# A change to a kernel

A Trainium2 kernel in raw Bass. Each change is traced through the code before it is run; then its result is given, and at the end why.

## The inputs

From the reference program:

~~~python
D_MODEL = 1024
BATCH = 1
SEQ = 512
DEPTH = 1
SB_HEADS = 8
SB_HEAD_DIM = 64
SB_WIDTH = SB_HEADS * SB_HEAD_DIM
SB_BLOCK = 128
GLA_HEADS = 4
GLA_DK = 64
GLA_DV = 128
GLA_KW = GLA_HEADS * GLA_DK
GLA_VW = GLA_HEADS * GLA_DV
GLA_RANK = 16
GLA_TAU = 16.0
GLA_CHUNK = 64
D_FF = 2816
CONV_WIDTH = 3
EPS = 1e-6
IN_SIZES = (SB_WIDTH, SB_WIDTH, SB_WIDTH,
            GLA_KW, GLA_KW, GLA_VW, GLA_VW,
            GLA_RANK,
            D_MODEL, D_MODEL)
IN_TOTAL = sum(IN_SIZES)
DEPTH_2 = 2
N_MIXERS = 2
N_A_LAYERS = (DEPTH_2 + 1) // 2
N_B_LAYERS = DEPTH_2 // 2
CHUNK = 128
GATE_WIDTH = D_MODEL
GATE_GROUPS = 8
GATE_GROUP_DIM = GATE_WIDTH // GATE_GROUPS
WINDOW_DILATIONS = ((128, 1), (512, 4), (2048, 16))
N_DIL_GROUPS = len(WINDOW_DILATIONS)
ATT_HEADS = 8
HEAD_DIM = 64
ATT_WIDTH = ATT_HEADS * HEAD_DIM
N_BUCKETS = 32
MAX_EXACT = N_BUCKETS // 2
REL_MAX_DISTANCE = max(w for w, _ in WINDOW_DILATIONS)
D_FF_2 = 4 * D_MODEL
NEG_INF = -1e30
def setup_inputs(seed=0):
    out = dict(first_inputs(seed))
    for name, value in second_inputs(seed + 1).items():
        if name != "x":
            out[name + "_2"] = value
    return out
def setup_inputs(seed=0):
    import zlib
    import numpy as np
    out = dict(_drawn_inputs(seed))
    spreads = {}
    factors = {'b_gate': 8.0,
     'b_alpha': 2.968,
     'gla_norm_g': 6.777,
     'norm_ffn_g': 3.176,
     'conv_b': 8.0,
     'a_ln_g_2': 2.889,
     'a_ln_b_2': 7.053}
    for name, (base, spread) in spreads.items():
        noise = np.random.default_rng([zlib.crc32(name.encode()), seed]).standard_normal(out[name].shape)
        drawn = base * np.exp(spread * noise) if base else spread * noise
        out[name] = __import__('jax').numpy.asarray(drawn.astype(out[name].dtype))
    for name, factor in factors.items():
        out[name] = (out[name] * factor).astype(out[name].dtype)
    return out
~~~

## The kernel

This version passes the check below. Parts that the changes do not touch are left out, as marked.

~~~python
import math
from contextlib import ExitStack
import numpy as np
import concourse.bass as bass
from concourse import mybir
F32 = mybir.dt.float32
F32R = mybir.dt.float32r
ALU = mybir.AluOpType
ACT = mybir.ActivationFunctionType
AX = mybir.AxisListType.X
P = 128
T = 512
# ... lines 13 to 15 left out
NT = T // P
# ... lines 17 to 19 left out
SLOTS = 4
LOOK = SLOTS - 1
UT = 8
DH = 64
VG = 128
GCH = 64
# ... lines 26 to 65 left out
R0 = {}
# ... lines 67 to 69 left out
    R0[_name] = _n
# ... lines 71 to 84 left out
START_HALVES = slice(0, UT * P // 2), slice(UT * P // 2, UT * P)
# ... lines 86 to 93 left out
CGU_BANKS = (6, 7)
SPATIAL_BEHIND = {3: (0,), 4: (1, 2), 5: (3, 4), 6: (5, 6), 7: (7,)}
CO = {0: 0, 1: 512, 3: 896, 2: 1024}
# ... lines 97 to 103 stand in the diff
LOGITS_AT, TURN_AT, SUMS_AT = {}, {}, {}
V_TURN_AT, V_SPLIT_AT = {}, {}
RESCALE_AT, WEIGHTS_AT = {}, {}
for _p in range(4):
    _d, _l = TICKS * (9 * _p + 6) - 1, TICKS * (9 * _p + 9)
    for _s in range(4):
        _n = 8 * _p + _s
        LOGITS_AT[_d + 3 * _s], TURN_AT[_d + 3 * _s + 2], SUMS_AT[_d + 3 * _s + 5] = _n, _n, _n
        _n += 4
        if _p < 3:
            LOGITS_AT[_l + 5 * _s + 1], TURN_AT[_l + 5 * _s + 3], SUMS_AT[_l + 5 * _s + 5] = _n, _n, _n
        else:
            LOGITS_AT[_l + (-2, -1, 1, 2)[_s]], TURN_AT[_l + (0, 1, 3, 4)[_s]], SUMS_AT[_l + 2 + _s] = _n, _n, _n
    for _o in range(3):
        _k = TICKS * (9 * _p + 3 * (_o + 1))
        V_TURN_AT[_k + (1 if _k < TICKS * DIL_UNITS else 0)] = 3 * _p + _o
        V_SPLIT_AT[_k + (2 if _k < TICKS * DIL_UNITS else 0)] = 3 * _p + _o
    RESCALE_AT[_l + (18 if _p < 3 else 4)] = _p
    WEIGHTS_AT[_l + (19 if _p < 3 else 5)] = _p
PAIRED = STEPS - 4
MULTIPLIED_AT = {}
for _t, _n in LOGITS_AT.items():
    if _n >= PAIRED:
# ... lines 127 to 133 stand in the diff
OUT_LO_AT = {149: 0, 150: 1}
PART_BANKS = {4: 7, 5: 3, 6: 4, 7: 5}
LAST_PARTS = (0, 1, 4, 5, 2, 6, 3, 7)
# ... lines 137 to 141 left out
LAST_TICK = TICKS * DIL_UNITS + KD + 1
HEAD_ROWS = slice(0, 64), slice(64, 128)
def step_of(n):
    return n // 8, n // 4 % 2, n % 4
def at(base, i=None, step=0):
    return base if i is None else i * step + base
class Chain:
    def __init__(self, eng, sem):
        self.eng, self.sem, self.n, self.i, self.step = eng, sem, 0, None, 0
    def __call__(self, ins):
        self.n += 1
        ins.then_inc(self.sem, 1)
        self.eng.wait_ge(self.sem, at(self.n, self.i, self.step))
# ... lines 155 to 161 left out
def build(nc, wst, gaw, xT, prm, cst, wup, wsT, bs, rb, onehot, fdram, out):
    es = ExitStack()
    with es:
        def sb(name, shape, dt=F32, st=es):
            return st.enter_context(nc.sbuf_tensor(name, shape, dt))
        def sem(name):
            return es.enter_context(nc.semaphore(name))
# ... lines 169 to 176 left out
        ident, ones = con[:, 0, :], con[:, 1, :]
# ... lines 178 to 188 left out
        PS = es.enter_context(nc.psum_tensor("ps", [P, 8 * T], F32))
        def bank(b, n=1):
            return PS[:, b * T:(b + n) * T]
# ... lines 192 to 235 left out
        with ExitStack() as m:
# ... lines 237 to 240 left out
            vt = sb("vt", [P, NT, D], F32, m)
            vr = sb("vr", [P, 2, NT, D], F32R, m)
# ... lines 243 to 246 left out
            st6 = sb("st6", [P, NT, 2, 6], F32, m)
            mv = sb("mv", [P, NT, 4], F32, m)
        with ExitStack() as m:
            mh = sb("mh", [P, 2, 16, T], F32R, m)
# ... lines 251 to 266 stand in the diff
            bias_b = sb("bias_b", [P, 4, LOGIT], F32, m)
            dp = sb("dp", [P, 2, 2, 256], F32, m)
            dpt = sb("dpt", [P, 2, 2, 512], F32R, m)
            fsb = dp[0:8, :, :, :].rearrange("p a b c -> p (a b c)")
            with ExitStack() as m2:
                ohs = sb("ohs", [97, 24 + 4 * 256], F32, m2)
            ohr = dpt[0:97, 0, :, :].rearrange("p a c -> p (a c)")
            rbr = dpt[0:97, 1, 0, 0:P]
            oro = sb("oro", [P, 2, T], F32R, m)
            orr = [oro, orm[:, 0, :, :], orm[:, 1, :, :], dqk[:, 1, 0:2, :]]
        def ga_weights(k=None):
            both = whi[:, SLOTS - 1, :].rearrange("p (k c) -> p k c", c=P)
            return both if k is None else both[:, k, :]
# ... lines 280 to 303 left out
        def half_cols(half):
            return slice(half * T // 2, (half + 1) * T // 2)
        def half_bank(half):
            return bank((A0["down11"] + KD - 1 + half) % 2)[:, 0:T // 2]
        def half_tiles(half):
            return range(half * NT // 2, (half + 1) * NT // 2)
        def mixed_halves(g):
            return bank(2 + 2 * (g % 2), 2).rearrange("p (t h c) -> p t h c", h=2, c=P)
        def out_pair(j):
            return orr[j][:, 0, :], orr[j][:, 1, :]
        def step_bank(n):
            return bank(4 + n % 2).rearrange("p (x c) -> p x c", x=2)
        def logit_half(n):
# ... lines 317 to 334 stand in the diff
        s_hi = sem("unit_hi_done")
        s_split = sem("unit_split_done")
        s_unit = sem("unit_multiplied")
# ... lines 338 to 361 left out
        s_r = sem("operand_split_done")
# ... lines 363 to 423 left out
        s_bmm = sem("bias_rows_multiplied")
        s_bdv = sem("bias_rows_copied")
        s_dqk = sem("dilated_qk_split")
# ... lines 427 to 445 stand in the diff
        s_perm = sem("dilated_rows_permuted")
        s_out = sem("out_stored")
        s_fin = sem("out_ready")
# ... lines 449 to 458 left out
        def mm3_heads(pe, heads, first, done=()):
            for i, (a, b) in enumerate(((0, 0), (1, 0), (0, 1))):
                for x, (o, w, v) in enumerate(heads):
                    ins = pe.matmul(o, w[a], v[b], start=first and i == 0, stop=i == 2, skip_group_check=True)
# ... lines 463 to 495 left out
        def _(pe):
# ... lines 497 to 622 left out
            def outputs(p, q):
                if q < 2:
                    pe.wait_ge(s_gdv, 8 * p + 5 + q)
                    for t in range(NT):
                        c = slice(t * P, (t + 1) * P)
                        both = gla_out(q)[:, t, :, :]
                        pe.matmul(both, gtok[:, 2 + 2 * q, c], gatr[:, 2 * q:2 * q + 2, c], start=t % 2 == 0, stop=False,
                                  skip_group_check=True)
                        pe.matmul(both[:, 0, :], gtok[:, 3 + 2 * q, c], gatr[:, 2 * q, c], start=False, stop=True, skip_group_check=True)
                for n in range(1, 8) if q == 3 else ():
                    c = slice(n * GCH, (n + 1) * GCH)
                    half = slice((n % 2) * GCH, (n % 2 + 1) * GCH)
                    for x, r in enumerate(HEAD_ROWS):
                        pe.matmul(gla_out(x)[:, n // 2, :, half], gstr[r, 0, n, :], gqk[r, 0:2, c], start=False, stop=False,
                                  skip_group_check=True)
                    for x, r in enumerate(HEAD_ROWS):
                        ins = pe.matmul(gla_out(x)[:, n // 2, 0, half], gstr[r, 1, n, :], gqk[r, 0, c], start=False, stop=True,
                                        skip_group_check=True)
# ... lines 641 to 675 left out
            def branch(n, count=1):
                if n == 1:
                    pe.wait_ge(s_sbk, 8)
                for j in range(n - 1, n - 1 + count):
                    order = (2, 0, 1, 3) if j == 0 else range(4)
                    def tile(k):
                        if j == 0:
                            pe.wait_ge(s_r, R0["ogla"] + order.index(k) + 1)
# ... lines 684 to 751 left out
            pe.wait_ge(s_r, R0["y"])
# ... lines 753 to 771 left out
            def positions_mixed(g):
                if g == 0:
                    pe.wait_ge(s_r, R0["ug"])
# ... lines 775 to 779 left out
                for t in range(NT):
                    both = mixed_halves(g)[:, t, :, :]
# ... lines 782 to 874 left out
            def logits(n):
                p, part, t = step_of(n)
                if n % 4 == 0:
                    pe.wait_ge(s_dqk, 6 * p + (6 if part else 4))
                if n % 2 == 0 and n or n > PAIRED:
                    pe.wait_ge(s_dad, n)
                rows = [slice(0, 64), slice(64, 128)]
                if part:
                    c = slice(T - (t + 1) * P, T - t * P)
                    k0 = (t - 1) * P if t else 0
                    blocks = [(2, c, slice(k0, (t + 1) * P), slice(0 if t else P, 2 * P))]
                else:
                    blocks = [(o, slice((3 - t) * P, (4 - t) * P), slice(t * P, (t + 1) * P), slice(o * P, (o + 1) * P)) for o in range(2)]
                for i, (o, q, k, c) in enumerate(blocks):
                    for a, b in ((0, 2), (1, 2), (0, 3)):
                        for x, r in enumerate(rows):
                            ins = pe.matmul(logit_half(n)[:, x, c], dqk[r, o, a, q], dqk[r, o, b, k],
                                            start=n % 2 == 0 and i == 0 and (a, b) == (0, 2), stop=b == 3, skip_group_check=True)
                ins.then_inc(s_dlo, 1)
            def turned(n):
                pe.wait_ge(s_dac, n + 1)
                if n >= 2:
                    pe.wait_ge(s_dsp, n - 1)
                for x in range(2):
                    for j in range(first_col(n) // P, 2):
                        c = slice(j * P, (j + 1) * P)
                        ins = pe.transpose(step_bank(n)[:, x, c], dp[:, n % 2, x, c], ident)
                ins.then_inc(s_dtr, 1)
            def sums(n):
                p, part, t = step_of(n)
                pe.wait_ge(s_dsp, n + 1)
# ... lines 906 to 930 stand in the diff
                ins.then_inc(s_dtv, 1)
            def out_part(m):
                if m == 0:
                    pe.wait_ge(s_r, R0["dilo"] + 3)
                if m < 4:
                    acc_wait(A0["dilout"] + m)
                if m == 4:
                    pe.wait_ge(s_dvs, 12)
                if m == 5:
                    pe.wait_ge(s_dad, STEPS)
                if m == 6:
                    pe.wait_ge(s_dsp, STEPS)
                for k in range(3):
# ... lines 944 to 946 left out
                    ins = mm3(pe, part_bank(m), w_tile(u % SLOTS, f), out_pair(k), k == 0, k == 2 and m < 4)
                    if f == UT - 1:
# ... lines 949 to 958 stand in the diff
                if tick in TURN_AT:
                    turned(TURN_AT[tick])
# ... lines 961 to 977 stand in the diff
                dense(U0["dil"] + k, A0["dil"] + k, full(1), xs, tick=lambda q: attend(TICKS * k + q), **own)
                if k == 0:
                    norm("down01")
            for tick in range(TICKS * 36, LAST_TICK):
                attend(tick)
            pe.wait_ge(s_r, R0["up10"])
            u = U0["dilout"] + 3
            unit_ready(u)
            for m in LAST_PARTS:
                if m < 4:
                    acc_wait(A0["dilout"] + 4 + m)
                ins = mm3(pe, part_bank(m), w_tile(u % SLOTS, m), out_pair(3), m < 4, True)
# ... lines 990 to 1016 left out
        def _(act):
            chain = Chain(act, s_ach)
            def hi(u, i=None, s=0):
# ... lines 1020 to 1025 left out
                act.activation(whi[:, n % SLOTS, :], raw[:, n % 2, :], ACT.Copy).then_inc(s_hi, 1)
# ... lines 1027 to 1036 left out
            def rms(name):
                act.wait_ge(s_nmm, N0[name] + 1)
                act.activation(rtmp[:, :], bank(7), ACT.Sqrt, bias=eps[:, 0:1], scale=1.0 / D).then_inc(s_nsq, 1)
# ... lines 1040 to 1054 left out
            for what, m in START_ORDER:
                if what == "ga":
                    act.wait_ge(s_gld, 16)
                    act.wait_ge(s_gaz, 1)
                    act.activation(ga_weights()[:, :, 0:GA], gaf[:, :, :], ACT.Copy).then_inc(s_gah, 1)
                elif what == "x":
# ... lines 1061 to 1063 left out
                    act.activation(xhi[:, m, :], h[:, m, :], ACT.Copy, scale=par[:, 8 * G_MIX + m:8 * G_MIX + m + 1]).then_inc(s_xhi, 1)
                else:
                    c = START_HALVES[what == "second"]
                    act.wait_ge(s_raw[m] if what == "second" else s_fld[m], 16)
                    act.activation(whi[:, m, c], raw[:, m, c], ACT.Copy).then_inc(s_hi if what == "second" else s_fhi, 1)
# ... lines 1069 to 1077 left out
            for what, p in GLA_PLAN:
# ... lines 1079 to 1081 left out
                elif what == "decay":
# ... lines 1083 to 1088 left out
                    act.activation(gt[:, 1, :], gt[:, 1, :], ACT.Ln, bias=1.0).then_inc(s_gad, 1)
                elif (what, p) == ("turn", 0):
# ... lines 1091 to 1094 left out
                    act.activation(gar[4 * GA:6 * GA, :], ga[:, :], ACT.Copy).then_inc(s_gah, 1)
                elif what == "cumulate":
# ... lines 1097 to 1101 left out
                    act.activation(gt[:, 6, :], gt[:, 3, :], ACT.Exp, scale=1 / TAU).then_inc(s_gad, 1)
                elif what == "norms":
                    for x in range(2):
# ... lines 1105 to 1107 left out
                        act.activation(grm[:, x, :], bank(5 + x), ACT.Sqrt, bias=eps[:, 0:1], scale=1.0 / VG).then_inc(s_gac, 1)
                if before == "outputs":
                    for x in range(2):
                        act.wait_ge(s_gpe, 11 * p_before + 8 + x)
                        act.activation(o_gla[:, 2 * p_before + x, :].rearrange("p (t c) -> p t c", c=P), gla_out(x)[:, :, 0, :],
                                       ACT.Copy).then_inc(s_goc, 1)
# ... lines 1114 to 1116 left out
            def outputs_swapped(p):
# ... lines 1118 to 1121 left out
                act.activation(swapped[DH:P, :], products_bank(p, 1)[0:DH, :], ACT.Copy).then_inc(s_swp, 1)
            def weights_hi(p, x):
                act.wait_ge(s_spe, 6 * p + 4 + x)
                act.activation(weights_pair(x)[0], turned_bank(p, x)[:, 0:CW], ACT.Copy).then_inc(s_swh, 1)
# ... lines 1126 to 1150 left out
            for j in range(KD):
# ... lines 1152 to 1155 left out
                for m in range(2):
                    f = 2 * j + m
                    g, b = (gate(KD + f), 1) if j < 4 else (gate(f - KD), 0)
                    act.activation(g, g, ACT.Sigmoid,
                                   bias=par[:, 8 * (G_BG + b) + f % KD:8 * (G_BG + b) + f % KD + 1]).then_inc(s_sig, 1)
# ... lines 1161 to 1164 left out
            act.activation(par[:, 8 * G_C1:8 * G_C1 + KD], par[:, 8 * G_C1:8 * G_C1 + KD], ACT.Sqrt, bias=eps[:, 0:1]).then_inc(s_gnc, 1)
# ... lines 1166 to 1172 left out
            with act.Fori(0, 2, 1) as i:
                for m in range(4):
# ... lines 1175 to 1180 left out
                    act.activation(xhi[:, k, :], h[:, k, :], ACT.Copy, scale=gain(G_X1)).then_inc(s_xhi, 1)
# ... lines 1182 to 1188 left out
            for n, e in enumerate((eps2, eps)):
                act.activation(rtk[:, NT * n:NT * n + NT], bank(7)[:, NT * n:NT * n + NT], ACT.Sqrt, bias=e[:, 0:1], scale=1.0 / D).then_inc(s_ctr, 1)
# ... lines 1191 to 1200 left out
            def v_hi(t):
                act.wait_ge(s_lnd, t + 1)
                act.activation(vr[:, 0, t, :], vt[:, t, :], ACT.Copy).then_inc(s_vhi, 1)
# ... lines 1204 to 1208 left out
            act.activation(mv[:, :, 2], mv[:, :, 1], ACT.Sqrt, bias=eps[:, 0:1]).then_inc(s_lns, 1)
# ... lines 1210 to 1214 left out
            def gated_hi(g):
                act.wait_ge(s_grw, g + 1)
                act.activation(ugh[:, g, :], rtm[:, g % 2, :], ACT.Copy).then_inc(s_uhi, 1)
# ... lines 1218 to 1231 left out
            def mlp(layer, g):
                for half in range(2):
# ... lines 1234 to 1258 left out
                    else:
# ... lines 1260 to 1268 left out
                        def last_rms(half):
                            t = half_tiles(half)
                            act.wait_ge(s_nmm, N0["down11"] + 1 + half)
                            act.activation(rtok[:, t[0]:t[-1] + 1], bank(7)[:, t[0]:t[-1] + 1], ACT.Sqrt, bias=eps[:, 0:1],
# ... lines 1273 to 1280 left out
            def factors(p):
                act.wait_ge(s_min, p + 1)
                for k in (1, 2):
                    ins = act.activation(cAB[:, k, :, p, :], cAB[:, k, :, p, :], ACT.Exp)
                ins.then_inc(s_mex, 1)
            def attend(tick):
                if tick in OUT_HI_AT:
                    hi(U0["dilout"] + OUT_HI_AT[tick])
# ... lines 1289 to 1295 stand in the diff
                    act.wait_ge(s_dtr, n + 1)
                    if n >= 2:
                        act.wait_ge(s_dpv, n - 1)
                    hi3 = dpt[:, n % 2, 0, :].rearrange("p (x c) -> p x c", x=2)
# ... lines 1300 to 1314 stand in the diff
            for k in range(36):
                hi(U0["dil"] + k)
                for q in range(TICKS):
                    attend(TICKS * k + q)
            for tick in range(TICKS * 36, LAST_TICK):
# ... lines 1320 to 1330 left out
        def _(dve):
# ... lines 1332 to 1351 left out
            def split(hi_, lo_, src, sem_=None):
                chain(dve.tensor_copy(hi_, src))
                ins = dve.tensor_tensor(lo_, src, hi_.bitcast(F32), ALU.subtract)
                if sem_ is None:
                    chain(ins)
                else:
                    ins.then_inc(sem_, 1)
            def residual(name, turns, nu, ng, g, own=None):
                u, a = U0[name], A0[name]
                step = nu // ng
                def group(m, b, i=None):
# ... lines 1363 to 1366 left out
                    dve.tensor_tensor(hm, hm, bank(b), ALU.add).then_inc(s_free, 1)
# ... lines 1368 to 1375 left out
            def rows(u, a, dst, i=None, us=0, b=None):
                dve.wait_ge(s_unit, at(u + 1, i, us))
                dve.tensor_tensor(dst, bank(a % 2 if b is None else b), rbc[:, :], ALU.mult).then_inc(s_free, 1)
            dve.memset(sq[:, :, :], 0.0).then_inc(s_wz, 1)
            dve.wait_ge(s_par, 16)
            def first_sum(m):
                dve.wait_ge(s_sqd, m + 1)
                if m == 1:
                    dve.tensor_tensor(ssum[:, :], sq8[:, 0, :], sq8[:, 1, :], ALU.add).then_inc(s_ss, 2)
                else:
                    dve.wait_ge(s_ss, m)
                    dve.tensor_tensor(ssum[:, :], ssum[:, :], sq8[:, m, :], ALU.add).then_inc(s_ss, 1)
# ... lines 1388 to 1412 left out
            dve.tensor_tensor(ga[:, :], bank(GA_BANK)[0:2 * GA, :], rbc[0:2 * GA, :], ALU.mult).then_inc(s_free, 1)
            def normed(f):
# ... lines 1415 to 1417 left out
                dve.scalar_tensor_tensor(o, o, par[:, C_GG + f:C_GG + f + 1], grm[:, f % 2, :], ALU.mult, ALU.mult).then_inc(s_gdn, 1)
# ... lines 1419 to 1427 left out
            for what, p in DVE_GLA_PLAN:
# ... lines 1429 to 1439 left out
                elif what == "cumulate":
# ... lines 1441 to 1447 left out
                    dve.tensor_tensor_scan(cum, smask[:, :], gt[:, 0, :], 0.0, ALU.mult, ALU.add).then_inc(s_gdc, 1)
                    dve.wait_ge(s_gdc, 3 * p + 1)
                    c3 = cum.rearrange("p (n c) -> p n c", c=GCH)
                    lastc = c3[:, :, GCH - 1:GCH].to_broadcast([P, 8, GCH])
                    dve.tensor_tensor(gt[:, 3, :].rearrange("p (n c) -> p n c", c=GCH), lastc, c3, ALU.subtract).then_inc(s_gdc, 1)
                elif what == "scale":
# ... lines 1454 to 1459 left out
                    dve.tensor_tensor(gt[:, 7, :], gf[:, 1, :], gt[:, 6, :], ALU.mult).then_inc(s_gdc, 1)
# ... lines 1461 to 1492 left out
            def qk(u, a, p, which=(0, 1), ahead=True):
                for j in which:
# ... lines 1495 to 1500 left out
                    dve.scalar_tensor_tensor(dst, bank((a + j) % 2), DH ** -0.5 if j == 0 else 1.0, rbc[:, :], ALU.mult,
                                             ALU.mult).then_inc(s_free, 1)
# ... lines 1503 to 1520 left out
            for p in range(4):
# ... lines 1522 to 1534 left out
                def broken(x):
# ... lines 1536 to 1540 left out
                    dve.tensor_tensor(b[:, 0:CW - 1], b[:, 0:CW - 1], k[:, 1:CW], ALU.mult).then_inc(s_swt, 1)
# ... lines 1542 to 1580 left out
            for j in range(KD):
# ... lines 1582 to 1591 left out
                for m in range(2):
# ... lines 1593 to 1595 left out
                    dve.tensor_tensor(g, g, bank(BRANCH_BANKS[a % 4]), ALU.mult).then_inc(s_free, 1)
# ... lines 1597 to 1607 left out
            dve.tensor_tensor(par[:, 8 * G_C1:8 * G_C1 + KD], g_fin, g_fin, ALU.mult).then_inc(s_gns, 1)
# ... lines 1609 to 1612 left out
            def hidden_tile(m, i=None):
# ... lines 1614 to 1623 left out
                dve.scalar_tensor_tensor(t, apad[:, 0:T], tap(0), t, ALU.mult, ALU.add).then_inc(s_cv, 1)
# ... lines 1625 to 1648 left out
            def statistics(f, t):
                dve.wait_ge(s_cac, NT * f + t + 1)
                chain(dve.bn_stats(st6[:, t, f, :], vt[:, t, f * T:(f + 1) * T]))
            def first_block_normed(m):
                dve.scalar_tensor_tensor(h[:, m, :], h[:, m, :], par[:, 8 * G_FIN + m:8 * G_FIN + m + 1], bank(6),
                                         ALU.mult, ALU.mult).then_inc(s_h2, 1)
# ... lines 1655 to 1675 left out
            def layer_norm(t):
                v = vt[:, t, :]
                dve.tensor_scalar(v, v, mv[:, t, 0:1], mv[:, t, 3:4], ALU.subtract, ALU.mult).then_inc(s_lnd, 1)
            def v_lo(t):
                dve.wait_ge(s_vhi, t + 1)
                dve.tensor_tensor(vr[:, 1, t, :], vt[:, t, :], vr[:, 0, t, :].bitcast(F32), ALU.subtract).then_inc(s_r, 1)
# ... lines 1682 to 1684 left out
            def gated(g):
                dve.wait_ge(s_spa, g + 1)
                dve.wait_ge(s_bs2, 1)
                if g >= 2:
                    dve.wait_ge(s_r, R0["ug"] + g - 1)
# ... lines 1690 to 1694 left out
                dve.scalar_tensor_tensor(m4, halves[:, :, 0, :], gain, m4, ALU.mult, ALU.add).then_inc(s_sgv, 1)
                dve.wait_ge(s_sgv, g + 1)
                dve.wait_ge(s_gu, g + 1)
                dve.tensor_tensor(rtm[:, g % 2, :], uf[:, g, :], rtm[:, g % 2, :], ALU.mult).then_inc(s_grw, 1)
            def gated_lo(g):
                dve.wait_ge(s_uhi, g + 1)
                dve.tensor_tensor(ugl[:, g, :], rtm[:, g % 2, :], ugh[:, g, :].bitcast(F32), ALU.subtract).then_inc(s_r, 1)
# ... lines 1702 to 1724 left out
            def mlp(layer, g):
                for half in range(2):
                    up, dn = f"up{layer}{half}", f"down{layer}{half}"
                    k0 = 32 * layer + 16 * half
                    def up_out(m, acc, i=None):
                        dve.wait_ge(s_unit, at(U0[up] + m + 1, i, 4))
                        dve.scalar_tensor_tensor(mr[:, m % 2, :], acc, 0.0, rbc[:, :], ALU.max, ALU.mult).then_inc(s_free, 1)
# ... lines 1732 to 1775 left out
                    else:
                        for m in range(KD - 1):
# ... lines 1778 to 1781 left out
                            dve.tensor_tensor(hm, hm, bank((A0[dn] + m) % 2), ALU.add).then_inc(s_free, 1)
# ... lines 1783 to 1790 left out
            def out_of_bank(k):
# ... lines 1792 to 1803 left out
                dve.scalar_tensor_tensor(back, acc, DH ** -0.5 if j == 0 else 1.0, r, ALU.mult,
                                         ALU.mult).then_inc(s_free, 1)
                dve.wait_ge(s_free, a + 1)
                if p and j == 0:
                    dve.wait_ge(s_dlo, 8 * p - (4 if o < 2 else 0))
                split(dqk[:, o, 2 * j, :], dqk[:, o, 2 * j + 1, :], dst, s_dqk)
# ... lines 1810 to 1835 stand in the diff
                elif m != LAST_PARTS[-1]:
                    dve.wait_ge(s_dop, 4 + LAST_PARTS.index(m) + 1)
                else:
                    dve.wait_ge(s_unit, U0["dilout"] + 4)
# ... lines 1840 to 1850 stand in the diff
                dve.wait_ge(s_dhi, n + 1)
                dve.tensor_tensor(lo3[:, :, c0:], step_bank(n)[:, :, c0:], hi3[:, :, c0:].bitcast(F32),
# ... lines 1853 to 1859 stand in the diff
                dve.wait_ge(s_dlo, bank_logits_done(n))
                if n >= 2:
                    dve.wait_ge(s_dac, n - 1)
# ... lines 1863 to 1878 stand in the diff
                    probs_lo(TURN_AT[tick])
                if tick in V_SPLIT_AT:
                    v = V_SPLIT_AT[tick]
# ... lines 1882 to 1890 stand in the diff
                    weights(WEIGHTS_AT[tick])
            dve.wait_ge(s_bld, 128)
            for tick in range(LAST_TICK):
                k, q = tick // TICKS, tick % TICKS
# ... lines 1895 to 1897 left out
                if q == 1 and k < 36:
                    lo(U0["dil"] + k)
                attend(tick)
# ... lines 1901 to 1907 stand in the diff
                if m < KD - 1:
                    add_part(m + 1, 1)
                x_lo(m, X0["dilout"] + m, G_MLP2 + 1)
# ... lines 1911 to 1917 left out
            def last_add(half):
                hm = h[:, KD - 1, half_cols(half)]
                dve.wait_ge(s_half, half + 1)
                dve.tensor_tensor(hm, hm, half_bank(half), ALU.add).then_inc(s_free, 1)
# ... lines 1922 to 1925 left out
            def last_normed(half, tiles):
                c = half_cols(half)
                dve.wait_ge(s_rbb, half + 1)
                for m in tiles:
                    dve.scalar_tensor_tensor(h[:, m, c], h[:, m, c], par[:, 8 * G_FIN2 + m:8 * G_FIN2 + m + 1], bank(6)[:, c],
                                             ALU.mult, ALU.mult).then_inc(s_fin, 1)
# ... lines 1932 to 1939 left out
        def _(pool):
# ... lines 1941 to 1968 left out
            for p in range(4):
                for x in range(2):
                    pool.wait_ge(s_sbk, 2 * p + x + 1)
                    for j in range(NT):
                        d = stick_and_keep(x, slice(ZO[j] + P * j, ZO[j] + P * j + P))
# ... lines 1974 to 1976 left out
            for f in range(KD):
                pool.wait_ge(s_free, A0["branch"] + KD + f + 1)
                if f >= 2:
                    pool.wait_ge(s_r, R0["y"] + f - 1)
                pool.tensor_tensor(yf[:, f % 2, :], gate(f), gate(KD + f), ALU.add).then_inc(s_yad, 1)
            sum_squares("wout")
            for m in range(KD):
                for n, dst in ((2 * m, ssum), (2 * m + 1, ssum2)):
# ... lines 1985 to 1987 left out
                    else:
                        pool.wait_ge(s_ss, S0["ffout"] + n - 1)
                        ins = pool.tensor_tensor(dst[:, :], dst[:, :], sq[:, n % 2, :], ALU.add)
                    ins.then_inc(s_ss, 1)
            pool.wait_ge(s_cld, 32)
            pool.affine_select(out=wsf[:, :, :], in_=wsf[:, :, :], pattern=[[0, KD], [1, P]], compare_op=ALU.is_ge, fill=0.0,
# ... lines 1994 to 2010 stand in the diff
    n, exact = 32, 16
    nf = np.maximum(distance, 1).astype(np.float32)
# ... lines 2013 to 2101 left out
~~~

## The check

Each version is built for the chip and then run in the instruction-level simulator with its race detector on. The run must end, and the outputs must be finite and agree with the reference within bounds. A version can fail by a data race, a semaphore race, a deadlock, NaN or inf, wrong values, a read of memory that it has not written, or a refusal by the build. The simulator fills memory that was never written with NaN and refuses most reads of bytes that still belong to an earlier tile.

## Change 1, to the kernel above

~~~diff
--- before.py
+++ after.py
@@ -97,7 +97,7 @@
 ZO = {3: 0, 2: 512, 0: 896, 1: 1024}
 CW = 1280
 LOGIT = 512
-DEN, NMAX, ROW = 2 * DH, 2 * DH + 2, 2 * DH + 4
+DEN, NMAX, STATS = 0, 2, 4
 TICKS = 4
 STEPS = 32
 DIL_UNITS = 36
@@ -127,7 +127,12 @@
         MULTIPLIED_AT[_t] = (_n,)
     elif _n % 2 == 0:
         MULTIPLIED_AT[_t - 1] = (_n, _n + 1)
-OUT_TURN_AT = {64: 0, 100: 1, 137: 2}
+FACTOR_ROWS_AT = {}
+FACTORS_ON_AT = {}
+for _p in range(3):
+    for _part in range(2):
+        FACTOR_ROWS_AT[TICKS * 9 * (_p + 1) + 21 + _part] = _p, _part
+        FACTORS_ON_AT[TICKS * 9 * (_p + 1) + 22 + _part] = _p, _part
 OUT_SPLIT_AT = {65: 0, 101: 1, 138: 2}
 PART_AT = {TICKS * DIL_UNITS + _m: _m for _m in range(8)}
 OUT_HI_AT = {148: 0, 150: 1, 151: 2}
@@ -251,16 +256,22 @@
             mr = sb("mr", [P, 2, T], F32, m)
             ms = sb("ms", [P, 2, T], F32, m)
         with ExitStack() as m:
-            oA = sb("oA", [P, NT, 4, ROW], F32, m)
-            oB = sb("oB", [P, NT, 4, ROW], F32, m)
-            oP = sb("oP", [P, NT, 4, ROW], F32, m)
+            oA = sb("oA", [P, T], F32, m)
+            oB = sb("oB", [P, T], F32, m)
+            oM = sb("oM", [P, T], F32, m)
+            sA = sb("sA", [P, NT, 4, STATS], F32, m)
+            sB = sb("sB", [P, NT, 4, STATS], F32, m)
+            sP = sb("sP", [P, NT, 4, STATS], F32, m)
+            cross = sb("cross", [P, 2, P], F32, m)
+            factored = sb("factored", [P, 2, NT, 2 * DH], F32, m)
+            own = sb("own", [P, 2, 2, P], F32, m)
             dqk = sb("dqk", [P, 3, 4, T], F32R, m)
-            dvt = sb("dvt", [P, 3, 2, T], F32R, m)
+            dvt = sb("dvt", [P, 3, NT, 4, DH], F32R, m)
             mtmp = sb("mtmp", [P, 2, T], F32, m)
             dvf = sb("dvf", [P, T], F32, m)
             dl = sb("dl", [P, 2, 2, 256], F32, m)
             cAB = sb("cAB", [P, 4, NT, 4, 2], F32, m)
-            sb("behind_mlp", [P, 36 * T - 3 * NT * 4 * ROW - 23 * T - NT * 32], F32, m)
+            sb("behind_mlp", [P, 36 * T - 28 * T - 3 * NT * 4 * STATS - 6 * P - NT * 32], F32, m)
             with ExitStack() as m2:
                 bias_a = sb("bias_a", [P, 4, LOGIT], F32, m2)
             orm = sb("orm", [P, 2, 2, T], F32R, m)
@@ -317,18 +328,18 @@
             return bank(2, 2).rearrange("p (x h c) -> p x h c", x=2, h=2)[:, :, n % 2, :]
         def bank_logits_done(n):
             return n + 1 if n >= PAIRED else n - n % 2 + 2
-        def sum_halves():
-            both = bank(6)[:, 0:2 * P].rearrange("p (x h d) -> p x h d", x=2, h=2)
-            return both[:, :, 0, :], both[:, :, 1, :]
-        def step_out(n):
+        def sum_parts(x):
+            return bank(6).rearrange("p (x h c) -> p x h c", x=2, h=2)[:, x, :, :]
+        def step_cols(n):
             p, part, t = step_of(n)
-            o = oA[:, t, p, 0:DEN] if part else oB[:, 3 - t, p, 0:DEN]
-            return o.rearrange("p (x d) -> p x d", x=2)
+            return (oA if part else oB)[:, (3 - t) * P:(4 - t) * P]
+        def stats_of(n):
+            p, part, t = step_of(n)
+            return sA[:, t, p, :] if part else sB[:, 3 - t, p, :]
+        def factor_bank(p, part):
+            return bank(6) if part else bank(7 if p < 3 else 2)
         def first_col(n):
             return P if step_of(n)[1:] == (1, 0) else 0
-        def weigh(eng, p, parts):
-            return [eng.tensor_tensor(o, o, cAB[:, k, :, p, :].unsqueeze(3).to_broadcast([P, NT, 2, DH]), ALU.mult)
-                    for k, o in ((k, tile[:, :, p, 0:DEN].rearrange("p t (x d) -> p t x d", d=DH)) for k, tile in parts)]
         def hl(tile, k):
             return tile[:, 0, k, :], tile[:, 1, k, :]
         s_raw = [sem("raw0_loaded"), sem("raw1_loaded")]
@@ -427,19 +438,20 @@
         s_dtv = sem("dilated_v_transposed")
         s_dvs = sem("dilated_v_split")
         s_dlo = sem("dilated_logits_multiplied")
-        s_dof = sem("dilated_outputs_copied")
+        s_dof = sem("dilated_outputs_complete")
+        s_dsm = sem("dilated_own_sums_added")
         s_min = sem("dilated_maxima_compared")
         s_mex = sem("merge_factors_done")
         s_fac = sem("first_merge_factors_ready")
         s_pmr = sem("first_pairs_merged")
-        s_mrg = sem("dilated_merged")
         s_dop = sem("dilated_projection_part")
-        s_otr = sem("dilated_outputs_transposed")
+        s_frw = sem("merge_factor_rows_spread")
+        s_fml = sem("merge_factors_multiplied")
         s_dtr = sem("dilated_transposed")
         s_dpv = sem("dilated_values_multiplied")
         s_dad = sem("dilated_bias_added")
         s_dlg = sem("dilated_logits_done")
-        s_dco = sem("dilated_outputs_half_copied")
+        s_dco = sem("dilated_sums_copied")
         s_dac = sem("dilated_exp_done")
         s_dhi = sem("dilated_probs_hi_done")
         s_dsp = sem("dilated_probs_split")
@@ -906,25 +918,23 @@
                 if n % 4 == 0:
                     pe.wait_ge(s_dvs, 3 * p + (3 if part else 2))
                 if n:
-                    pe.wait_ge(s_dof, n)
-                start = True
+                    pe.wait_ge(s_dco, n)
+                if n % 8 == 0 and n:
+                    pe.wait_ge(s_fml, 2 * p)
                 for x in range(2):
                     for j in range(first_col(n) // P, 2):
                         o, kt = (2, t - 1 + j) if part else (j, t)
-                        v = slice(kt * P + 64 * x, kt * P + 64 * x + 64)
                         c = slice(x * 256 + j * P, x * 256 + (j + 1) * P)
-                        both = bank(6)[:, x * P:(x + 1) * P].rearrange("p (h d) -> p h d", h=2)
-                        pe.matmul(both, dpt[:, n % 2, 0, c], dvt[:, o, :, v], start=start, stop=False, skip_group_check=True)
-                        ins = pe.matmul(both[:, 0, :], dpt[:, n % 2, 1, c], dvt[:, o, 0, v], start=False, stop=True,
-                                        skip_group_check=True)
-                        start = False
+                        both = bank(6)[:, x * 256:(x + 1) * 256].rearrange("p (h c) -> p h c", h=2)
+                        ins = pe.matmul(both, dvt[:, o, kt, 2 * x:2 * x + 2, :].rearrange("p b d -> p (b d)"), dpt[:, n % 2, :, c],
+                                        start=x == 0 and j == first_col(n) // P, stop=j == 1, skip_group_check=True)
                 ins.then_inc(s_dpv, 1)
             def v_turned(v):
                 pe.wait_ge(s_free, A0["dil"] + 3 * (v + 1))
                 if v:
                     pe.wait_ge(s_dvs, v)
-                if v in (5, 8, 11):
-                    pe.wait_ge(s_r, R0["dilo"] + v // 3)
+                if v in (4, 7, 10):
+                    pe.wait_ge(s_fml, 2 * (v // 3) - 1)
                 for t in range(NT):
                     src = dvf[:, t * P:(t + 1) * P] if v % 3 == 2 else dvf[:, t::4]
                     ins = pe.transpose(bank(7)[:, t * P:(t + 1) * P], src, ident)
@@ -949,10 +959,17 @@
                         ins.then_inc(s_unit, 1)
                 if m < 4:
                     ins.then_inc(s_dop, 1)
-            def outputs_turned(j, b):
+            def factor_rows(p, part):
+                pe.wait_ge(s_fac, 2 * p + part + 1)
+                if part:
+                    pe.wait_ge(s_dco, 8 * p + 8)
+                elif p < 3:
+                    pe.wait_ge(s_dvs, 3 * p + 4)
+                else:
+                    pe.wait_ge(s_dad, STEPS)
                 for t in range(NT):
-                    ins = pe.transpose(bank(b)[:, t * P:(t + 1) * P], oA[:, t, j, 0:DEN], ident)
-                ins.then_inc(s_otr, 1)
+                    ins = pe.transpose(factor_bank(p, part)[:, (3 - t) * P:(4 - t) * P], factored[:, part, t, :], ident)
+                ins.then_inc(s_frw, 1)
             def attend(tick):
                 if tick in SUMS_AT:
                     sums(SUMS_AT[tick])
@@ -961,17 +978,14 @@
                 for n in MULTIPLIED_AT.get(tick, ()):
                     logits(n)
                 if tick == TICKS * DIL_UNITS + 7:
-                    pe.wait_ge(s_mrg, 1)
-                    outputs_turned(3, 2)
+                    factor_rows(3, 0)
+                    factor_rows(3, 1)
                 if tick in PART_AT:
                     out_part(PART_AT[tick])
                 if tick in V_TURN_AT:
                     v_turned(V_TURN_AT[tick])
-                if tick in OUT_TURN_AT:
-                    j = OUT_TURN_AT[tick]
-                    pe.wait_ge(s_pmr, j + 1)
-                    pe.wait_ge(s_dvs, 3 * j + 5)
-                    outputs_turned(j, 7)
+                if tick in FACTOR_ROWS_AT:
+                    factor_rows(*FACTOR_ROWS_AT[tick])
             for k in range(36):
                 xs = x_tile if k else fresh(x_tile, s_x, X0["down01"])
                 own = dict(banks=(DIL_BANK,) * 2, free=True) if k == 2 else {}
@@ -1289,7 +1303,12 @@
                 if tick in SUMS_AT:
                     n = SUMS_AT[tick]
                     act.wait_ge(s_dpv, n + 1)
-                    act.activation(step_out(n), sum_halves()[0], ACT.Copy).then_inc(s_dco, 1)
+                    if n >= 2:
+                        act.wait_ge(s_dof, n - 1)
+                    for x, r in enumerate(HEAD_ROWS):
+                        act.activation(own[r, n % 2, :, :], sum_parts(x)[r, :, :], ACT.Copy)
+                        ins = act.activation(cross[r, n % 2, :], sum_parts(x)[HEAD_ROWS[1 - x], 0, :], ACT.Copy)
+                    ins.then_inc(s_dco, 1)
                 if tick in TURN_AT:
                     n = TURN_AT[tick]
                     c0 = first_col(n)
@@ -1300,15 +1319,14 @@
                     act.activation(hi3[:, :, c0:], step_bank(n)[:, :, c0:], ACT.Copy).then_inc(s_dhi, 1)
                 if tick in LOGITS_AT:
                     n = LOGITS_AT[tick]
-                    p, part, t = step_of(n)
-                    o, tt = (oA, t) if part else (oB, 3 - t)
+                    stats = stats_of(n)
                     c0 = first_col(n)
                     act.wait_ge(s_dlg, n + 1)
                     if n >= 2:
                         act.wait_ge(s_dtr, n - 1)
                     for x in range(2):
-                        ins = act.activation(dp[:, n % 2, x, c0:], dl[:, n % 2, x, c0:], ACT.Exp, bias=o[:, tt, p, NMAX + x:NMAX + x + 1],
-                                             accum_out=o[:, tt, p, DEN + x:DEN + x + 1])
+                        ins = act.activation(dp[:, n % 2, x, c0:], dl[:, n % 2, x, c0:], ACT.Exp, bias=stats[:, NMAX + x:NMAX + x + 1],
+                                             accum_out=stats[:, DEN + x:DEN + x + 1])
                     ins.then_inc(s_dac, 1)
                 if tick in RESCALE_AT:
                     factors(RESCALE_AT[tick])
@@ -1810,26 +1828,32 @@
             def rescale(p):
                 dve.wait_ge(s_perm, 64 * (p + 1))
                 dve.wait_ge(s_dlg, 8 * p + 8)
-                nA, nB = oA[:, :, p, NMAX:ROW], oP[:, :, p, NMAX:ROW]
+                nA, nB = sA[:, :, p, NMAX:STATS], sP[:, :, p, NMAX:STATS]
                 chain(dve.tensor_tensor(cAB[:, 0, :, p, :], nA, nB, ALU.min))
                 chain(dve.tensor_tensor(cAB[:, 1, :, p, :], cAB[:, 0, :, p, :], nA, ALU.subtract))
                 dve.tensor_tensor(cAB[:, 2, :, p, :], cAB[:, 0, :, p, :], nB, ALU.subtract).then_inc(s_min, 1)
             def weights(p):
                 c1, c2, c3 = (cAB[:, k, :, p, :] for k in (1, 2, 3))
-                dA, dB = oA[:, :, p, DEN:NMAX], oP[:, :, p, DEN:NMAX]
+                dA, dB = sA[:, :, p, DEN:NMAX], sP[:, :, p, DEN:NMAX]
                 dve.wait_ge(s_mex, p + 1)
                 dve.wait_ge(s_dac, 8 * p + 8)
                 chain(dve.tensor_tensor(dA, dA, c1, ALU.mult))
                 chain(dve.tensor_tensor(dB, dB, c2, ALU.mult))
                 chain(dve.tensor_tensor(dA, dA, dB, ALU.add))
                 chain(dve.reciprocal(c3, dA))
-                chain(dve.tensor_tensor(c1, c1, c3, ALU.mult))
-                dve.tensor_tensor(c2, c2, c3, ALU.mult).then_inc(s_fac, 1)
-                if p == 3:
-                    dve.wait_ge(s_fac, 4)
-                    dve.wait_ge(s_dof, STEPS)
-                    chain(weigh(dve, 3, [(1, oA), (2, oP)])[1])
-                    dve.tensor_tensor(oA[:, :, 3, 0:DEN], oA[:, :, 3, 0:DEN], oP[:, :, 3, 0:DEN], ALU.add).then_inc(s_mrg, 1)
+                if p:
+                    dve.wait_ge(s_frw, 2 * p)
+                for part, c in enumerate((c2, c1)):
+                    c, r = (v.unsqueeze(3).to_broadcast([P, NT, 2, DH]) for v in (c, c3))
+                    dve.tensor_tensor(factored[:, part, :, :].rearrange("p t (x d) -> p t x d", d=DH), c, r, ALU.mult).then_inc(s_fac, 1)
+            def factors_on(p, part):
+                dve.wait_ge(s_frw, 2 * p + part + 1)
+                dve.wait_ge(s_dof, 8 * p + 4 * part + 4)
+                if part:
+                    dve.tensor_tensor(oA[:, :], oA[:, :], factor_bank(p, part), ALU.mult).then_inc(s_fml, 1)
+                else:
+                    m3, f3 = (v.rearrange("p (i s) -> p i s", s=4) for v in (oM[:, :], factor_bank(p, part)))
+                    dve.tensor_tensor(m3, oB[:, :].rearrange("p (s i) -> p i s", s=4), f3, ALU.mult).then_inc(s_fml, 1)
             def add_part(m, part):
                 if part == 0:
                     dve.wait_ge(s_dop, m + 1)
@@ -1840,11 +1864,13 @@
                 if part and m == 0:
                     dve.wait_ge(s_free, A0["dilout"] + 4)
                 dve.tensor_tensor(h[:, m, :], h[:, m, :], part_bank(m), ALU.add).then_inc(s_free, 1)
-            def outputs_split(j, b):
-                dve.wait_ge(s_otr, j + 1)
-                b3 = bank(b).rearrange("p (t q) -> p t q", q=P)[:, :, ::-1]
-                o_hi, o_lo = (o.rearrange("p (t q) -> p t q", q=P) for o in out_pair(j))
-                split(o_hi, o_lo, b3, s_r)
+            def outputs_split(j):
+                if j < 3:
+                    dve.wait_ge(s_pmr, j + 1)
+                else:
+                    dve.wait_ge(s_fml, 8)
+                    chain(dve.tensor_tensor(oM[:, :], oM[:, :], oA[:, :], ALU.add))
+                split(*out_pair(j), oM[:, ::-1], s_r)
             def probs_lo(n):
                 c0 = first_col(n)
                 hi3, lo3 = (dpt[:, n % 2, part, :].rearrange("p (x c) -> p x c", x=2) for part in range(2))
@@ -1853,7 +1879,6 @@
                                   ALU.subtract).then_inc(s_dsp, 1)
             def logits_masked(n):
                 p, part, t = step_of(n)
-                o, tt = (oA, t) if part else (oB, 3 - t)
                 c0 = first_col(n)
                 b0 = 0 if part else 256
                 z = logit_half(n)
@@ -1863,16 +1888,12 @@
                 dve.tensor_tensor(dl[:, n % 2, :, c0:], z[:, :, c0:256], bias_of(p)[:, :, b0 + c0:b0 + 256],
                                   ALU.add).then_inc(s_dad, 1)
                 dve.wait_ge(s_dad, n + 1)
-                dve.tensor_reduce(o[:, tt, p, NMAX:ROW], dl[:, n % 2, :, c0:], AX, ALU.max, negate=True).then_inc(s_dlg, 1)
+                dve.tensor_reduce(stats_of(n)[:, NMAX:STATS], dl[:, n % 2, :, c0:], AX, ALU.max, negate=True).then_inc(s_dlg, 1)
             def attend(tick):
                 if tick in OUT_LO_AT:
                     lo(U0["dilout"] + OUT_LO_AT[tick])
                 if PART_AT.get(tick - 1, 4) < 4:
                     add_part(PART_AT[tick - 1], 0)
-                if tick in SUMS_AT:
-                    n = SUMS_AT[tick]
-                    dve.wait_ge(s_dco, n + 1)
-                    dve.tensor_tensor(step_out(n), sum_halves()[1], step_out(n), ALU.add).then_inc(s_dof, 1)
                 if tick in LOGITS_AT:
                     logits_masked(LOGITS_AT[tick])
                 if tick in TURN_AT:
@@ -1882,9 +1903,11 @@
                     dve.wait_ge(s_dtv, v + 1)
                     if v >= 3:
                         dve.wait_ge(s_dpv, 8 * (v // 3) - (4 if v % 3 < 2 else 0))
-                    split(dvt[:, v % 3, 0, :], dvt[:, v % 3, 1, :], bank(7), s_dvs)
+                    split(dvt[:, v % 3, :, 0::3, :], dvt[:, v % 3, :, 1:3, :], bank(7).rearrange("p (t x d) -> p t x d", x=2, d=DH), s_dvs)
+                if tick in FACTORS_ON_AT:
+                    factors_on(*FACTORS_ON_AT[tick])
                 if tick in OUT_SPLIT_AT:
-                    outputs_split(OUT_SPLIT_AT[tick], 7)
+                    outputs_split(OUT_SPLIT_AT[tick])
                 if tick in RESCALE_AT:
                     rescale(RESCALE_AT[tick])
                 if tick in WEIGHTS_AT:
@@ -1901,7 +1924,9 @@
                 if late and k <= 36:
                     out_of_bank(k - 1)
                 if tick == 150:
-                    outputs_split(3, 2)
+                    factors_on(3, 0)
+                    factors_on(3, 1)
+                    outputs_split(3)
             lo(U0["dilout"] + 2)
             add_part(0, 1)
             for m in range(KD):
@@ -1994,17 +2019,20 @@
                                base=0, channel_multiplier=-1).then_inc(s_cpo, 1)
             sum_squares("cgout")
             sum_squares("down01")
-            for p in range(4):
-                pool.wait_ge(s_dof, 8 * p + 4)
-                for t in range(NT):
-                    pool.dma_start(oP[:, t, p:p + 1, :], oB[96 - 32 * t:P - 32 * t, :, p:p + 1, :]).then_inc(s_perm, 16)
-                if p == 3:
-                    break
-                pool.wait_ge(s_fac, p + 1)
-                pool.wait_ge(s_dof, 8 * p + 8)
-                chain(weigh(pool, p, [(1, oA), (2, oP)])[1])
-                o = oA[:, :, p, 0:DEN]
-                pool.tensor_tensor(o, o, oP[:, :, p, 0:DEN], ALU.add).then_inc(s_pmr, 1)
+            for n in range(STEPS):
+                p, part, t = step_of(n)
+                o = step_cols(n)
+                pool.wait_ge(s_dco, n + 1)
+                pool.tensor_tensor(o, own[:, n % 2, 0, :], own[:, n % 2, 1, :], ALU.add).then_inc(s_dsm, 1)
+                pool.wait_ge(s_dsm, n + 1)
+                pool.tensor_tensor(o, o, cross[:, n % 2, :], ALU.add).then_inc(s_dof, 1)
+                if n % 8 == 3:
+                    pool.wait_ge(s_dac, n + 1)
+                    for t in range(NT):
+                        pool.dma_start(sP[:, t, p:p + 1, :], sB[96 - 32 * t:P - 32 * t, :, p:p + 1, :]).then_inc(s_perm, 16)
+                if n % 8 == 7 and p < 3:
+                    pool.wait_ge(s_fml, 2 * p + 2)
+                    pool.tensor_tensor(oM[:, :], oM[:, :], oA[:, :], ALU.add).then_inc(s_pmr, 1)
             sum_squares("dilout")
             sum_squares("down11", KD - 1)
 def bucket(distance):
~~~

### Trace

1. Hunks in order.
- Constants: DEN, NMAX and STATS become 0, 2, 4.
- Tick tables: FACTOR_ROWS_AT and FACTORS_ON_AT replace OUT_TURN_AT.
- SBUF: oA, oB, oM [P,T]; sA, sB, sP; cross, factored, own; dvt reshaped; pad resized.
- Helpers: sum_parts, step_cols, stats_of, factor_bank.
- Semaphores: s_mrg and s_otr go; s_dsm, s_frw and s_fml come.
- PE: sums is transposed; v_turned has a new wait; factor_rows uses banks 7/2 and 6.
- ACT: four copies from bank 6; exp statistics in sA/sB.
- DVE: weights, factors_on, outputs_split, the dvt split; SUMS work removed.
- Pool: a per-step adder, the permuting DMA on statistics only, and the pair merge.

2. Space. Tiles: 3T + 192 + 256 + 2T + 512 + 12T + 6T + 2T + T + 2T + 128 words. That is 28T + 3·16·4 + 6P + 128, exactly what the pad subtracts. The pad is 18432−14336−192−768−128 = 3008, positive. The total stays 36T, so bias_a, orm and later tiles keep their addresses. The used part ends at word 15424, inside mh (16384 words). First writes follow PE dil units, which are issued after the down01 matmuls that read mh.

3. Does sums pair the right heads? The split puts hi in dvt blocks 0 and 3 (`0::3`), lo in 1 and 2. For x=0 the stationary operand is blocks 0,1: rows 0–63 are V hi, 64–127 V lo. For x=1 blocks 2,3 give lo in 0–63 and hi in 64–127. ACT copies own from HEAD_ROWS[x], where hi sits, with both probability parts, and cross from the other rows, part 0. The three products are hi·hi, hi·lo, lo·hi. The moving operand is [P,2,128], 256 columns, stationary 128 columns; both are legal.

4. Accumulation bits in bank 6. Only x=0 at the first j has start. The Trainium skill's PSUM page says start clears the bits of the whole bank over the written quadrants; the output has 128 rows, so x=1 finds clear bits and overwrites at its first j. With first_col=P (n=0), j is only 1 and start is `j == first_col(n) // P`, true. x=1 uses columns 256–511, disjoint.

5. Column order. oA receives reversed position (3−t)·128+r. Old output reversed each tile, giving token (t+1)·128−1−r; `oM[:, ::-1]` gives 511−(3−t)·128−r, the same number.
For B, the DMA sets sP[4i+s, t] = sB[96−32t+i, s], so A position 4j+s matches B position 128s+j, j=32(3−t)+i. factors_on reads oB as "(s i)" and writes oM as "(i s)": the same map. Factor columns come from `(3 - t) * P`, A order. factored part 0 is c2 (B) and part 1 is c1 (A); `enumerate((c2, c1))` agrees.

6. Bank 6 reuse. PE sums n waits `s_dco` n, incremented by the fourth ACT copy on an in-order queue. factor_rows part 1, p=0, waits s_dco 8. Sums n=8 waits s_fml 2, after DVE's read of bank 6. Middle trip: n=16 waits 4. Last: factor_rows(3,1) waits s_dco 32. Can ACT and DVE meet there? ACT's n=8 copy needs s_dpv 9, behind that s_fml wait.

7. Bank 7. V turns fall at ticks 13, 25, 37, 49, 61. factor_rows(0,0) is at 57 and waits s_dvs 4, v=3 split at 50. v=4 waits s_fml 1, DVE tick 58. For p=1: rows 93, v=6 at 85 (s_dvs 7), v=7 at 97 waits s_fml 3. For p=2: rows 129, s_dvs 10, v=10 at 133 waits 5. At p=3 bank 2 is used after s_dad 32; out_part 4 to 7 use 7, 3, 4, 5.

8. own and cross. ACT n≥2 waits `s_dof` n−1, so step n−2's second Pool add is complete before that slot is rewritten. Pool waits s_dco n+1 for both. Its two adds have an s_dsm wait between them, which answers the skill's warning about unfenced Pool instructions. The copy across partition halves has ACT operands starting at 64 and 0, both quadrant starts; outputs_swapped has the same form, and no printed rule forbids it.

9. oA, oB, oM. Pool n=0..3 writes oB, n=4..7 oA. DVE part 0 waits s_dof 4, part 1 s_dof 8. Pool at n=7 waits s_fml 2, then merges into oM and only then writes oB at n=8. DVE reads oM at tick 65 after s_pmr 1. The next oM write is DVE tick 94, after that read on the same in-order engine, with many completed chains between. At p=3, s_fml 8 precedes the DVE add, which is chained before the split.

10. Statistics. DMA reads sB maxima (DVE) and sums (ACT). Pool waits `s_dac` n+1; ACT had waited s_dlg n+1, so both are covered. sP slots differ by p and are read after s_perm. rescale waits s_dlg 8p+8, weights s_dac 8p+8. factored reuse is guarded by s_frw 2p. c3 is chained before its broadcast read.

11. Removed DVE waits on s_dco. Did they guard dpt? probs_lo waits s_dhi, and ACT waited s_dpv n−1 before the hi write. dl is guarded by s_dac; dvt by s_dpv; orr[3], in dqk, by s_frw 7 on PE after all logits. Nothing is left bare.

12. Deadlock. p=0: logits 7 at tick 52, rescale 54, weights 55, sums 7 at 56, rows 57/58, factors_on 58/59, Pool merge, split 65. Pool's s_fml 2 wait blocks the merge and the steps from 8 on; step 8's sums are at 64. ACT sums 10 needs s_dof 9, later still.
End: weights(3) at 149 needs s_perm 256 from n=27, sums at 145. DVE after tick 150 waits s_frw 7 and 8, from PE tick 151. PE reaches 151 through out_part 144–150, needing s_dad 32 (146), s_dsp 32 (148) and add_part at ticks up to 148. No cycle. s_pmr 3 and split at 138 follow s_fml 6 at 131.

13. Names. PE's `own = dict(...)` is local to the PE function; ACT and Pool take the tile unless an unseen line rebinds it. The generator in weights evaluates `(c, c3)` before rebinding c. VectorE instructions have one PSUM input each; Pool touches no PSUM.

14. Weighing. No fault was found. The riskiest access is PE's reuse of banks 6 and 7 for factors, closed by `pe.wait_ge(s_fml, 2 * p)` and the v in (4, 7, 10) wait. Left-out lines hold a small remaining risk. The forecast is a pass.

Verdict before the run: it passes the check (chance of passing: 86 in 100).

### Result

The version passed the check. It also gave the right result on a Trainium2 chip.

## Why change 1 passed

A near version failed with a data race:

~~~text
PsumBankConflict: PSUM bank conflict (core 0): DVE READ(ps) and the earlier Activation READ(ps) both use PSUM bank 6, partitions 0-31, and nothing orders them: the earlier instruction is Activation instruction #502 and engine DVE is only synchronized with Activation instructions through #501.
Prior Instruction I-9915 : ACT Activation out=[dt.float32@lows_set:[[256, 64], [1, 128]]] in=[dt.float32@ps_set+3200:[[4096, 64], [1, 128]], 0, 1, 0] func=ActivationFunctionType.Copy 
[cut]
~~~

From that version to this one (the hunks that bear on the fault; 4 others are left out):

~~~diff
--- before.py
+++ after.py
@@ -329,6 +329,6 @@
         def bank_logits_done(n):
             return n + 1 if n >= PAIRED else n - n % 2 + 2
-        def sum_parts(x, half):
-            return bank(6).rearrange("p (x h c) -> p x h c", x=2, h=2)[:, x, half, :]
+        def sum_parts(x):
+            return bank(6).rearrange("p (x h c) -> p x h c", x=2, h=2)[:, x, :, :]
         def step_cols(n):
             p, part, t = step_of(n)
@@ -920,6 +919,5 @@
                     pe.wait_ge(s_dvs, 3 * p + (3 if part else 2))
                 if n:
-                    pe.wait_ge(s_dsm, n)
-                    pe.wait_ge(s_dcl, n)
+                    pe.wait_ge(s_dco, n)
                 if n % 8 == 0 and n:
                     pe.wait_ge(s_fml, 2 * p)
@@ -965,6 +963,5 @@
                 pe.wait_ge(s_fac, 2 * p + part + 1)
                 if part:
-                    pe.wait_ge(s_dsm, 8 * p + 8)
-                    pe.wait_ge(s_dcl, 8 * p + 8)
+                    pe.wait_ge(s_dco, 8 * p + 8)
                 elif p < 3:
                     pe.wait_ge(s_dvs, 3 * p + 4)
@@ -1307,10 +1304,10 @@
                     n = SUMS_AT[tick]
                     act.wait_ge(s_dpv, n + 1)
-                    act.activation(cross[0:DH, :], sum_parts(0, 0)[DH:P, :], ACT.Copy)
-                    act.activation(cross[DH:P, :], sum_parts(1, 0)[0:DH, :], ACT.Copy).then_inc(s_dco, 1)
                     if n >= 2:
                         act.wait_ge(s_dof, n - 1)
-                    act.activation(lows[0:DH, n % 2, :], sum_parts(0, 1)[0:DH, :], ACT.Copy)
-                    act.activation(lows[DH:P, n % 2, :], sum_parts(1, 1)[DH:P, :], ACT.Copy).then_inc(s_dcl, 1)
+                    for x, r in enumerate(HEAD_ROWS):
+                        act.activation(own[r, n % 2, :, :], sum_parts(x)[r, :, :], ACT.Copy)
+                        ins = act.activation(cross[r, n % 2, :], sum_parts(x)[HEAD_ROWS[1 - x], 0, :], ACT.Copy)
+                    ins.then_inc(s_dco, 1)
                 if tick in TURN_AT:
                     n = TURN_AT[tick]
@@ -1898,10 +1895,4 @@
                 if PART_AT.get(tick - 1, 4) < 4:
                     add_part(PART_AT[tick - 1], 0)
-                if tick in SUMS_AT:
-                    n = SUMS_AT[tick]
-                    o = step_cols(n)
-                    dve.wait_ge(s_dco, n + 1)
-                    dve.tensor_tensor(o[0:DH, :], sum_parts(0, 0)[0:DH, :], cross[0:DH, :], ALU.add)
-                    dve.tensor_tensor(o[DH:P, :], sum_parts(1, 0)[DH:P, :], cross[DH:P, :], ALU.add).then_inc(s_dsm, 1)
                 if tick in LOGITS_AT:
                     logits_masked(LOGITS_AT[tick])
@@ -2032,7 +2023,8 @@
                 p, part, t = step_of(n)
                 o = step_cols(n)
+                pool.wait_ge(s_dco, n + 1)
+                pool.tensor_tensor(o, own[:, n % 2, 0, :], own[:, n % 2, 1, :], ALU.add).then_inc(s_dsm, 1)
                 pool.wait_ge(s_dsm, n + 1)
-                pool.wait_ge(s_dcl, n + 1)
-                pool.tensor_tensor(o, o, lows[:, n % 2, :], ALU.add).then_inc(s_dof, 1)
+                pool.tensor_tensor(o, o, cross[:, n % 2, :], ALU.add).then_inc(s_dof, 1)
                 if n % 8 == 3:
                     pool.wait_ge(s_dac, n + 1)
~~~

The easiest place to break is PSUM bank 6, which PE, ACT and DVE all use. The rule comes from a skill page and the message: two engines may not access one bank and quadrant together, even if both only read. In the near version ACT raised `s_dco` after the `cross` copies and went on to read bank 6 for `lows`. DVE waited only on `s_dco` before reading `sum_parts(0, 0)[0:DH, :]`. The message shows exactly this: ACT #502 writes `lows` from `ps`, DVE is synchronized only through #501, and the conflict is in partitions 0-31.

The passing version removes that DVE read. ACT makes all four copies, and `ins.then_inc(s_dco, 1)` sits on the last. Pool then adds `own` and `cross` from SBUF, so it never touches PSUM.

DVE still reads bank 6 in `factors_on(p, 1)`, but through a chain: `pe.wait_ge(s_dco, 8 * p + 8)`, the transposes, `s_frw`, then DVE. In the other direction, `pe.wait_ge(s_fml, 2 * p)` holds step 8's matmuls until DVE has read the factors, and ACT waits for those matmuls on `s_dpv`. The SBUF slots `n % 2` are freed by `act.wait_ge(s_dof, n - 1)`.

The trace in hindsight. The forecast was right. Steps 6 and 8 decided it: `s_dco` rises on the fourth copy, factor rows wait for 8, 16, 24 and 32, later sums wait for `s_fml` 2, 4 and 6, and the slots of `own` and `cross` wait on `s_dof`. One detail of step 4 is false: `first_col` returns P where `step_of(n)[1:] == (1, 0)`, which is n = 4, 12, 20 and 28, not n=0. The step's conclusion stands, because `start` uses the same `first_col(n) // P` at every n. The recounts agree: pad 3008 words, factor rows at ticks 57, 93 and 129, factors applied at 58 and 59, step 8's sums at 64. Step 13 leaned on left-out lines for the name `own`, and step 8 on the form of `outputs_swapped` for copies across partition halves; the simulator accepts both, and the chip run gave the right result. The pass also settles the closing ticks of step 12 as free of deadlock.

To carry over. When partial sums leave one PSUM bank through several copies, check that the semaphore releasing another engine onto that bank is raised by the last access, not by an earlier one, even where both engines only read.
